# A change to a kernel

A Trainium2 kernel in Tile for eight cores. Each change is traced through the code before it is run; then its result is given, and at the end why.

## The inputs

From the reference program:

~~~python
D_MODEL = 1024
BATCH = 1
SEQ = 1024
DEPTH = 1
HEAD_DIM = 64
N_ATTN_HEADS = 8
N_KV_GROUPS = 2
HEADS_PER_GROUP = N_ATTN_HEADS // N_KV_GROUPS
ATTN_WIDTH = N_ATTN_HEADS * HEAD_DIM
CONV_WIDTH = D_MODEL - ATTN_WIDTH
KV_WIDTH = N_KV_GROUPS * HEAD_DIM
N_BRANCH = 3
CMP_BLOCK = 32
CMP_STRIDE = 16
CMP_HIDDEN = 4 * HEAD_DIM
SEL_BLOCK = 64
SEL_TOPK = 16
WINDOW = 512
Q_BLOCK = 128
CONV_K = 3
D_FF = 4 * D_MODEL
IN_WIDTH = ATTN_WIDTH + 6 * KV_WIDTH + N_BRANCH * N_ATTN_HEADS + 3 * CONV_WIDTH
EPS = 1e-6
NEG = -1e30
FORCE_BONUS = 1e4
kernel_name = "nsa_shortconv_hymba_trunk"
_drawn_inputs = setup_float32
def setup_float32(seed: int = 0) -> dict:
    key = jax.random.key(0)
    ks = jax.random.split(key, 16)
    f32 = jnp.float32
    def nrm(k, shape, scale):
        return jax.random.normal(k, shape, f32) * scale
    return {
        'x': nrm(ks[0], (BATCH, SEQ, D_MODEL), 1.0),
        'g_mix_norm': 1.0 + nrm(ks[1], (DEPTH, D_MODEL), 0.02),
        'w_in': nrm(ks[2], (DEPTH, D_MODEL, IN_WIDTH), D_MODEL ** -0.5),
        'g_q': 1.0 + nrm(ks[3], (DEPTH, HEAD_DIM), 0.02),
        'g_k': 1.0 + nrm(ks[4], (DEPTH, N_BRANCH, HEAD_DIM), 0.02),
        'pe_cmp': nrm(ks[5], (DEPTH, 2, CMP_BLOCK, HEAD_DIM), 0.1),
        'w_cmp1': nrm(ks[6], (DEPTH, 2, CMP_BLOCK * HEAD_DIM, CMP_HIDDEN), (CMP_BLOCK * HEAD_DIM) ** -0.5),
        'b_cmp1': nrm(ks[7], (DEPTH, 2, CMP_HIDDEN), 0.01),
        'w_cmp2': nrm(ks[8], (DEPTH, 2, CMP_HIDDEN, HEAD_DIM), CMP_HIDDEN ** -0.5),
        'b_cmp2': nrm(ks[9], (DEPTH, 2, HEAD_DIM), 0.01),
        'conv_w': nrm(ks[10], (DEPTH, CONV_K, CONV_WIDTH), CONV_K ** -0.5),
        'g_out': 1.0 + nrm(ks[11], (DEPTH, D_MODEL), 0.02),
        'w_o': nrm(ks[12], (DEPTH, D_MODEL, D_MODEL), (2 * DEPTH * D_MODEL) ** -0.5),
        'g_ffn_norm': 1.0 + nrm(ks[13], (DEPTH, D_MODEL), 0.02),
        'w_up': nrm(ks[14], (DEPTH, D_MODEL, D_FF), D_MODEL ** -0.5),
        'w_down': nrm(ks[15], (DEPTH, D_FF, D_MODEL), (2 * DEPTH * D_FF) ** -0.5),
    }
def setup_float32(seed=0):
    import zlib
    import numpy as np
    out = dict(_drawn_inputs(seed))
    spreads = {}
    factors = {'g_mix_norm': 2.831,
     'g_q': 8.0,
     'g_k': 8.0,
     'b_cmp1': 8.0,
     'b_cmp2': 8.0,
     'g_out': 4.544,
     'g_ffn_norm': 4.103}
    for name, (base, spread) in spreads.items():
        noise = np.random.default_rng([zlib.crc32(name.encode()), seed]).standard_normal(out[name].shape)
        drawn = base * np.exp(spread * noise) if base else spread * noise
        out[name] = __import__('jax').numpy.asarray(drawn.astype(out[name].dtype))
    for name, factor in factors.items():
        out[name] = (out[name] * factor).astype(out[name].dtype)
    return out
def setup_inputs():
    return {k: jnp.asarray(v).astype(jnp.bfloat16) for k, v in setup_float32(0).items()}
~~~

## The kernel

This version passes the check below. Parts that the changes do not touch are left out, as marked.

~~~python
import numpy as np
import ml_dtypes
import concourse.bass as bass
from concourse import mybir
from concourse.libnrt import PhysicalAddress
from concourse.replica_groups import get_dma_mask_from_physical, logical_to_physical_core_id
BF = mybir.dt.bfloat16
F16 = mybir.dt.float16
F32 = mybir.dt.float32
AF = mybir.ActivationFunctionType
ALU = mybir.AluOpType
AX = mybir.AxisListType
POOL = mybir.EngineType.Pool
NEG = -1e30
EPS = 1e-6
MS = 128.0
DBG = None
OW = (256, 256, 256, 128, 128)
PB = {"mp": 3, "sp": 2, "o": 2, "cv": 1}
def input_shard_spec():
    return {
        "w_cmp1": (None, "hbm", None, None),
        "pe_cmp": (None, "hbm", None, None),
        "b_cmp1": (None, "hbm", None),
        "w_cmp2": (None, "hbm", None, None),
        "b_cmp2": (None, "hbm", None),
        "conv_w": (None, None, "hbm"),
        "w_up": (None, None, "hbm"),
        "w_down": (None, "hbm", None),
    }
def _tables():
# ... lines 32 to 37 left out
    blk = ((k // 64) == (q // 64)).astype(np.float32)
# ... lines 39 to 41 left out
    cm = np.where((16 * n + 31 <= t) & (n < 63), 0.0, NEG).astype(ml_dtypes.bfloat16)
    aug = np.zeros((8, 7, 3136), np.float32)
# ... lines 44 to 46 left out
    for r in range(8):
# ... lines 48 to 52 left out
        for b, (lo, pos) in enumerate(((1024, tt), (2048, tt), (3072, ce))):
            w = len(pos)
            aug[r, b, lo : lo + w] = MS
# ... lines 56 to 60 left out
    return cbf, cf16, cm, aug.astype(np.float16), flag
def _phys(arm, r):
    node = int(arm) // 128
    return logical_to_physical_core_id(arm.logical - arm.logical % 8 + r, node)
def _peer(arm, r):
    p = _phys(arm, r)
    pa = PhysicalAddress.from_phys(p)
    return dict(pid=pa.pnc, routing_id=pa.rid, dma_engine_mask=get_dma_mask_from_physical(arm.pa.phys, p))
def _masks(arm, src, dests):
    m = {d: get_dma_mask_from_physical(_phys(arm, src), _phys(arm, d)) for d in dests}
    small = min(m.values(), key=lambda v: bin(v).count("1"))
    rest = {v & ~small for v in m.values()} - {0}
    if any(v != small for v in m.values()) and len(rest) == 1:
        m = {d: small if v == small else v & ~small for d, v in m.items()}
    else:
        m = {d: small for d in dests}
    return m
def _fused(cc, arm, r, moves, sem):
    masks = _masks(arm, r, {d for d, _, _ in moves})
    out = []
    for mask in sorted(set(masks.values())):
        pieces = []
        for d, dst, src in moves:
            if masks[d] == mask:
                p = _peer(arm, d)
                to = bass.Dst(dst, rid=p["routing_id"], pnc=p["pid"], write_sem=sem.sem)
                pieces.append(([bass.Src(src)], [to]))
        out.append(bass.RemoteDMATransfer(pieces=pieces, dma_engine_mask=mask))
    cc.remote_dma_fused(out)
def _fused_incs(arm, r, group):
    return sum(bin(_masks(arm, q, group)[r]).count("1") for q in group)
def _incs(arm, senders):
    return sum(bin(get_dma_mask_from_physical(_phys(arm, r), arm.pa.phys)).count("1") for r in senders)
def kernel(tc, ins, outs):
# ... lines 95 to 102 left out
    qa = pid // 2
    sh = pid % 2
    def rsqrt(eng, out, in_, scale):
        nc.scalar.activation(out, in_, AF.Ln, bias=eps_t[0 : out.shape[0], :], scale=scale)
        nc.scalar.activation(out, out, AF.Exp, scale=-0.5)
    from contextlib import ExitStack
    with ExitStack() as es:
        sb = es.enter_context(tc.sbuf_pool(name="sb", bufs=1))
        wk = es.enter_context(tc.sbuf_pool(name="wk", bufs=2))
        ps = es.enter_context(tc.psum_pool(name="ps", bufs=2))
        def T(shape, dt, name, tag=None):
            return sb.tile(shape, dt, name=name, tag=tag or name)
        def bank(name, tag, shape=(128, 512), dt=F32):
            return ps.tile(list(shape), dt, name=name, tag=tag, bufs=PB[tag])
        def dump(name, ap):
            if DBG is None:
                return
            DBG[name] = 1
            d = nc.dram_tensor("dbg_" + name, list(ap.shape), ap.dtype)
            nc.sync.dma_start(out=d.ap() if hasattr(d, "ap") else d[:], in_=ap)
        xt = T([128, 2, 1024], BF, "xt")
        xh = T([18, 1024], BF, "xh")
        xo = T([128, 1024], BF, "xo")
        wq = T([128, 8, 256], BF, "wq")
        wkk = T([128, 8, 2, 64], BF, "wkk")
        wv = T([128, 8, 140], BF, "wv")
        wc = T([128, 8, 128], BF, "wc")
        wcv = T([128, 8, 3, 256], BF, "wcv", tag="tg_wcv")
        cbf = T([128, 384], BF, "cbf")
        cf = T([128, 256], F16, "cf")
        cm = T([64, 1024], BF, "cm")
# ... lines 134 to 136 left out
        w1 = T([128, 16, 256], BF, "w1", tag="tg_w1")
        w2 = T([128, 2, 64], BF, "w2")
# ... lines 139 to 141 left out
        Qa = T([71, 1024], F16, "Qa")
        Ks = T([71, 1024], F16, "Ks")
        Kw = T([71, 1024], F16, "Kw")
        Kc = T([71, 64], F16, "Kc")
        V = T([128, 8, 2, 65], BF, "V")
        Vc = T([64, 65], BF, "Vc")
        G = T([128, 8, 3], F32, "G")
        cmp_in = T([64, 8, 16], F32, "cmp_in")
# ... lines 150 to 156 left out
        ident = cbf[:, 0:128]
        idf = cf[:, 0:128]
        blk = cf[:, 128:256]
        x_d = ins["x"][0]
        wi = ins["w_in"][0].rearrange("(k p) f -> p k f", p=128)
# ... lines 162 to 166 left out
        nc.sync.dma_start(out=xh[0:2, :], in_=x_d[bass.ds((qa * 256 + 1022) % 1024, 2), :])
        nc.sync.dma_start(out=xh[2:18, :], in_=x_d[bass.ds((qa * 256 + 256) % 1024, 16), :])
# ... lines 169 to 173 left out
        aug = d_aug[bass.ds(pid, 1)].rearrange("o p f -> (o p) f")
# ... lines 175 to 178 left out
        nc.sync.dma_start(out=wc[:], in_=wi[:, :, bass.ds(sh * 128 + 512, 128)])
        nc.sync.dma_start(out=w1[:], in_=ins["w_cmp1"][0, 0].rearrange("(i p) h -> p i h", p=128))
        nc.sync.dma_start(out=Kc[64:71, :], in_=aug[:, 3072:3136])
        nc.scalar.dma_start(out=cbf[:], in_=d_cbf[:, :])
        nc.scalar.dma_start(out=cf[:], in_=d_cf16[:, :])
        def rowA(n, src):
            k = src.shape[0]
            nc.gpsimd.dma_start(out=vecA[n : n + k, 0 : src.shape[1]], in_=src)
        def row(n, src, c0=0):
            k = src.shape[0]
            nc.gpsimd.dma_start(out=vecB[n : n + k, c0 : c0 + src.shape[1]], in_=src)
# ... lines 190 to 215 left out
        cc = es.enter_context(
            tc.collective(
                replica_groups=groups,
                shared_outs=[
                    t[:] for t in (Qa, Ks, Kw, V, G, cmp_in, cvT, at, h2p, prt, *ogs)
                ],
# ... lines 222 to 224 left out
        S_QK, S_V, S_CMP, S_CV, S_AT, S_H2 = cc.sems[:6]
        S_PR = cc.sems[7 : 7 + len(OW)]
        S_OUT = cc.sems[7 + len(OW) :]
# ... lines 228 to 230 left out
        def load_conv(src):
            nc.vector.tensor_copy(wcv[0:1, 0, :, 0:1], src.unsqueeze(1).to_broadcast([1, 3, 1]))
            for i in range(3):
                nc.sync.dma_start(out=wcv[:, :, i, :], in_=wi[:, :, bass.ds(sh * 256 + 1304 + 512 * i, 256)])
        def load_wo(src):
            nc.gpsimd.tensor_copy(wo[0:1, 0:8:4, 0:1], src.unsqueeze(1).to_broadcast([1, 2, 1]))
            nc.gpsimd.tensor_copy(wo[64:65, 0, 0:1], src)
            for s in range(2):
                nc.sync.dma_start(
                    out=wo[64 * s : 64 * s + 64, 0:4, :],
                    in_=wo_d[256 * s : 256 * s + 256, :].rearrange("(a d) f -> d a f", d=64),
                )
            nc.sync.dma_start(out=wo[:, 4:8, :], in_=wo_d[512:1024, :].rearrange("(k p) f -> p k f", p=128))
            nc.sync.dma_start(out=xo[:], in_=x_d[bass.ds(pid * 128, 128), :])
        def load_up(eng, src, i0, i1):
            eng.tensor_copy(
                wup[0:1, 0, 256 * i0 : 256 * i1 : 256], src.to_broadcast([1, i1 - i0])
            )
            for i in range(i0, i1):
                nc.sync.dma_start(out=wup[:, :, 256 * i : 256 * i + 256], in_=wu_d[:, :, 256 * i : 256 * i + 256])
        def load_down(src):
            nc.gpsimd.tensor_copy(wdn[0:1, 0:16:2, 0:1], src.unsqueeze(1).to_broadcast([1, 8, 1]))
            for i in range(8):
                nc.sync.dma_start(out=wdn[:, 2 * i : 2 * i + 2, :], in_=wd_d[:, 2 * i : 2 * i + 2, :])
# ... lines 255 to 260 left out
        ss = T([128, 3], F32, "ss")
        rs = T([128, 3], F32, "rs")
        junk = T([128, 2, 1024], BF, "junk")
        hn = T([128, 2, 1024], F16, "hn", tag="tg_hn")
        hh = T([18, 1024], F16, "hh")
        hT = T([128, 8, 274], F16, "hT")
        g_mix = vA[:, 0:8].unsqueeze(2)
        nc.scalar.activation(junk[:, 0, :], xt[:, 0, :], AF.Square, accum_out=ss[:, 0:1])
        nc.vector.scalar_tensor_tensor(
            junk[:, 1, :], xt[:, 1, :], 1.0, xt[:, 1, :], ALU.mult, ALU.mult, accum_out=ss[:, 1:2]
        )
        for t in range(2):
# ... lines 273 to 277 left out
            ts = slice(2 + 128 * t, 130 + 128 * t)
# ... lines 279 to 293 left out
        QT = T([128, 2, 256], F16, "QT")
        KT = T([128, 256], F16, "KT")
        for m in (0, 1, 2):
# ... lines 297 to 300 left out
            sq = wk.tile([128, 256], BF, name="sq")
# ... lines 302 to 304 left out
            rq = wk.tile([128, 256], F32, name="rq")
# ... lines 306 to 315 left out
        vB = T([128, 41], F32, "vB")
# ... lines 317 to 344 left out
        for arm in tc.SwitchCoreId([POOL]):
# ... lines 346 to 365 left out
            )
            cc.wait_inc(S_QK, 2 * _fused_incs(arm, r, mine), acquire=[Ks[:], Kw[:], Qa[:]])
            cc.wait_inc(S_V, _fused_incs(arm, r, mine), acquire=[V[:], G[:]])
        load_conv(KT[0:1, 0:1])
        zc = bank("zc", "mp")
        for k in range(8):
            nc.tensor.matmul(zc[:, 0:272], wc[:, k, :], hT[:, k, 2:274], start=(k == 0), stop=(k == 7))
        B = T([128, 3, 272], F16, "B")
        nc.gpsimd.memset(B[:], 0.0)
        for g in range(2):
            nc.vector.tensor_copy(B[0:64, g, :], zc[64 * g : 64 * g + 64, 0:272])
            nc.vector.tensor_copy(B[64:128, g, 0:271], zc[64 * g : 64 * g + 64, 1:272])
        nc.vector.tensor_copy(B[:, 2, 0:32].rearrange("p (i u) -> p i u", u=2)[:, :, 0], vB[:, 25:41])
        hd = bank("hd", "mp", (128, 2, 3, 16))
# ... lines 380 to 388 left out
        b1 = T([128, 2], F32, "b1")
        nc.vector.tensor_tensor(b1[:], hd[:, :, 2, 0], vB[:, 22:24], ALU.add)
        y = T([128, 2, 32], F32, "y")
        y2 = T([128, 2, 32], F32, "y2")
        gl = T([128, 2, 32], BF, "gl")
# ... lines 394 to 407 left out
        cp = bank("cp", "cv")
        for j in range(2):
            nc.tensor.matmul(cp[0:64, 0:32], w2[:, j, :], gl[:, j, :], start=(j == 0), stop=(j == 1))
        csrc = T([64, 4, 2, 16], F32, "csrc")
# ... lines 412 to 418 left out
        inc = cc.remote_dma_broadcast_einops(
            cmp_in[:],
            csrc[:].rearrange("p a g n -> p (a g) n"),
            remote_sem=S_CMP,
            rearrange="R p S f -> S p R f",
        )
        cc.wait_inc(S_CMP, inc, acquire=[cmp_in[:]])
        load_wo(cmp_in[0:1, 0, 0:1])
        load_up(nc.gpsimd, cmp_in[0:1, 0, 0:1], 0, 4)
        ci = cmp_in[:].rearrange("p (a s) n -> p a s n", s=2)
        ksq = T([64, 64], BF, "ksq")
        nc.scalar.activation(ksq[:].rearrange("p (a n) -> p a n", a=4), ci[:, :, 0, :], AF.Square)
        kcp = bank("kcp", "cv")
        nc.tensor.matmul(kcp[0:64, 0:64], blk[0:64, 0:64], ksq[:], start=True, stop=True)
        kcr = T([64, 64], F32, "kcr")
        rsqrt(None, kcr[:], kcp[0:64, 0:64], 1.0 / 64)
        gk0 = T([64, 1], F32, "gk0")
# ... lines 436 to 444 left out
        vcb = T([64, 64], BF, "vcb")
        nc.vector.tensor_copy(vcb[:].rearrange("p (a n) -> p a n", a=4), ci[:, :, 1, :])
        vcp = bank("vcp", "cv", (128, 1024), BF)
# ... lines 448 to 456 left out
        M_c = cbf[:, 128:256]
        M_f = cbf[:, 256:384]
        osb = T([128, 8, 64], BF, "osb")
        def qk(out, i, kt, s0, s1, win, first=True):
            n = 128 * (s1 - s0)
            masks = []
            if s1 == i + 1:
                masks.append((n - 128, M_c))
            if win and i >= 4 and s0 == i - 4:
                masks.append((0, M_f))
            nc.tensor.matmul(
                out[:, 0:n], Qa[:, 128 * i : 128 * i + 128], kt[:, 128 * s0 : 128 * s1], start=first, stop=not masks
            )
            for mi, (c0, mk) in enumerate(masks):
                nc.tensor.matmul(out[:, c0 : c0 + 128], mk, ident, start=False, stop=(mi == len(masks) - 1))
        def max_pass(c, tiles):
            st = T([128, 2, 3, 2], F32, f"st{c}")
            nc.vector.memset(st[:], -3e38)
            for ti, i in enumerate(tiles):
                n = i + 1
                if n <= 2:
                    mp = bank("mp", "mp")
                    for b, kt in enumerate((Ks, Kw)):
                        qk(mp[:, 128 * n * b : 128 * n * (b + 1)], i, kt, 0, n, b == 1)
                    nc.vector.tensor_reduce(
                        st[:, ti, 0:2, 0],
                        mp[:, 0 : 256 * n].rearrange("p (b k) -> p b k", b=2),
                        axis=AX.X,
                        op=ALU.max,
                    )
                    continue
                for b, (kt, lo) in enumerate(((Ks, 0), (Kw, max(0, i - 4)))):
                    cuts = list(range(lo, n, 4))
                    for si, s0 in enumerate(cuts):
                        s1 = min(n, s0 + 4)
                        mp = bank("mp", "mp")
                        qk(mp, i, kt, s0, s1, b == 1)
                        nc.vector.tensor_reduce(
                            st[:, ti, b, si : si + 1], mp[:, 0 : 128 * (s1 - s0)], axis=AX.X, op=ALU.max
                        )
            t0 = tiles[0]
            mc = bank("mc", "mp", (128, 2, 64))
            for ti, i in enumerate(tiles):
                nc.tensor.matmul(mc[:, ti, :], Qa[:, 128 * i : 128 * i + 128], Kc[:], start=True, stop=False)
                nc.tensor.matmul(
                    mc[:, ti, :], cm[:, 128 * i : 128 * i + 128], ident[0:64, 0:64], start=False, stop=True
                )
            nc.vector.tensor_reduce(st[:, :, 2, 0:1], mc[:], axis=AX.X, op=ALU.max)
            nc.vector.tensor_scalar(st[:, :, 2, 0:1], st[:, :, 2, 0:1], -8e6, None, ALU.max)
            mx = T([128, 2, 3], F32, f"mx{c}")
            nc.vector.tensor_tensor(mx[:].unsqueeze(3), st[:, :, :, 0:1], st[:, :, :, 1:2], ALU.max)
            mh = T([128, 2, 3], F16, f"mh{c}")
            nc.vector.tensor_scalar(mh[:], mx[:], -1.0 / MS, None, ALU.mult)
            mt = bank("mt", "mp")
            for ti in range(2):
                nc.tensor.matmul(mt[64:67, 128 * ti : 128 * ti + 128], mh[:, ti, :], idf, start=True, stop=True)
            nc.scalar.activation(Qa[64:67, 128 * t0 : 128 * t0 + 256], mt[64:67, 0:256], AF.Copy)
        def exp_pass(c, tiles):
            t0, t1 = tiles[0], tiles[1]
            q0c = 128 * t0
            o = bank("o", "o", (128, 3, 2, 65))
            segs = [(0, 0, t0, t1 + 1)]
            for b in (2, 1):
                for kb in range(max(0, t0 - 4) if b == 2 else 0, t1 + 1):
                    segs.append((b, kb, max(kb, t0), (min(kb + 5, t1 + 1) if b == 2 else t1 + 1)))
            groups_ = []
            for sg in segs:
                n = 128 * (sg[3] - sg[2])
                if not groups_ or groups_[-1][0] + n > 512 or groups_[-1][1][-1][0] == 0:
                    groups_.append([0, []])
                groups_[-1][1].append(sg)
                groups_[-1][0] += n
            first = True
            for gi, (tot, gs) in enumerate(groups_):
                sp = bank("sp", "sp")
                P = wk.tile([128, 512], BF, name="P", bufs=4)
                c0 = 0
                for si, (b, kb, i0, i1) in enumerate(gs):
                    n = 128 * (i1 - i0)
                    if b == 0:
                        nc.tensor.matmul(sp[0:64, 0:n], Kc[:], Qa[:, 128 * i0 : 128 * i1], start=True, stop=False)
                        nc.tensor.matmul(
                            sp[0:64, 0:n], ident[0:64, 0:64], cm[:, 128 * i0 : 128 * i1], start=False, stop=True
                        )
                    else:
                        kt = Kw if b == 2 else Ks
                        masks = []
                        if i0 == kb:
                            masks.append((0, M_c))
                        if b == 2 and i1 == kb + 5:
                            masks.append((n - 128, M_f))
                        nc.tensor.matmul(
                            sp[:, c0 : c0 + n],
                            kt[:, 128 * kb : 128 * kb + 128],
                            Qa[:, 128 * i0 : 128 * i1],
                            start=True,
                            stop=not masks,
                        )
                        for mi, (m0, mk) in enumerate(masks):
                            nc.tensor.matmul(
                                sp[:, c0 + m0 : c0 + m0 + 128], ident, mk, start=False, stop=(mi == len(masks) - 1)
                            )
                    c0 += n
                np_ = 64 if gs[0][0] == 0 else 128
                nc.scalar.activation(P[0:np_, 0:tot], sp[0:np_, 0:tot], AF.Exp)
                c0 = 0
                for si, (b, kb, i0, i1) in enumerate(gs):
                    for i in range(i0, i1):
                        last = gi == len(groups_) - 1 and si == len(gs) - 1 and i == i1 - 1
                        rhs = Vc[:] if b == 0 else V[:, kb, 2 - b if b == 2 else 0, :]
                        if b == 2:
                            rhs = V[:, kb, 1, :]
                        nc.tensor.matmul(
                            o[:, b, i - t0, :],
                            P[0:np_, c0 + 128 * (i - i0) : c0 + 128 * (i - i0) + 128],
                            rhs,
                            start=first,
                            stop=last,
                        )
                        first = False
                    c0 += 128 * (i1 - i0)
            rc = T([128, 3, 2], F32, f"rc{c}")
            nc.vector.tensor_scalar(rc[:].unsqueeze(3), o[:, :, :, 64:65], 1e-30, None, ALU.max)
            nc.vector.reciprocal(rc[:], rc[:])
            nc.vector.tensor_tensor(rc[:], rc[:], G[:, t0 : t0 + 2, :].rearrange("p t b -> p b t"), ALU.mult)
            acc = wk.tile([128, 3, 2, 64], F32, name="acc")
            nc.vector.tensor_tensor(
                acc[:], o[:, :, :, 0:64], rc[:].unsqueeze(3).to_broadcast([128, 3, 2, 64]), ALU.mult
            )
            nc.vector.tensor_tensor(acc[:, 0], acc[:, 0], acc[:, 1], ALU.add)
            nc.vector.tensor_tensor(osb[:, t0 : t0 + 2, :], acc[:, 0], acc[:, 2], ALU.add)
        CH = [(6, 7), (4, 5), (2, 3), (0, 1)]
        max_pass(0, CH[0])
        max_pass(1, CH[1])
        exp_pass(0, CH[0])
        cvs = T([128, 2, 2, 128], BF, "cvs")
        for j in range(2):
            zs = []
            for i in range(3):
                z = bank("zcv", "cv")
                for k in range(8):
                    nc.tensor.matmul(
                        z[:, 0:258], wcv[:, k, i, 128 * j : 128 * j + 128], hT[:, k, 0:258], start=(k == 0), stop=(k == 7)
                    )
                zt = wk.tile([128, 258], F32, name=f"zt{i}", bufs=1)
                nc.scalar.activation(zt[:], z[:, 0:258], AF.Copy)
                zs.append(zt)
            zh, zg, zb = zs
            nc.gpsimd.tensor_tensor(zh[:], zg[:], zh[:], ALU.mult)
            ws = []
            for t in range(3):
                wt = wk.tile([128, 256], F32, name=f"cw{t}", bufs=1)
                nc.scalar.activation(
                    wt[:], zh[:, t : t + 256], AF.Copy, scale=vB[:, 16 + 2 * t + j : 17 + 2 * t + j]
                )
                ws.append(wt)
            v0 = ws[0]
            nc.gpsimd.tensor_tensor(v0[:], v0[:], ws[1][:], ALU.add)
            nc.gpsimd.tensor_tensor(v0[:], v0[:], ws[2][:], ALU.add)
            nc.gpsimd.tensor_tensor(
                cvs[:, :, j, :],
                zb[:, 2:258].rearrange("p (s t) -> p s t", s=2),
                v0[:].rearrange("p (s t) -> p s t", s=2),
                ALU.mult,
            )
        dump("cvs", cvs[:])
        for arm in tc.SwitchCoreId([POOL]):
            r = arm.logical % 8
            s = r % 2
            for j in (s, 1 - s):
                cc.remote_dma(cvT[:, 2 * s : 2 * s + 2, :], cvs[:, j], remote_sem=S_CV, **_peer(arm, r - s + j))
            cc.wait_inc(S_CV, _incs(arm, [r, r ^ 1]), acquire=[cvT[:]])
        max_pass(2, CH[2])
        exp_pass(1, CH[1])
        max_pass(3, CH[3])
        exp_pass(2, CH[2])
        exp_pass(3, CH[3])
        dump("osb", osb[:])
        inc = cc.remote_dma_broadcast_einops(
            at[:], osb[:], remote_sem=S_AT, rearrange="R p S f -> S p R f"
        )
        cc.wait_inc(S_AT, inc, acquire=[at[:]])
        load_up(nc.gpsimd, at[0:1, 0, 0:1], 4, 8)
        csq = T([128, 4, 128], BF, "csq")
# ... lines 641 to 676 left out
        xf = T([128, 1024], F32, "xf", tag="tg_xf")
# ... lines 678 to 703 left out
        for side, src in enumerate((h2, h2p)):
            aa = actb[:, side]
            actT.append(aa)
            for f4 in range(4):
# ... lines 708 to 718 left out
                rl = wk.tile([128, 4, 128], BF, name="rl")
                nc.scalar.activation(rl[:], up[:], AF.Relu)
                nc.vector.tensor_tensor(aa[:, 4 * f4 : 4 * f4 + 4, :], rl[:], rl[:], ALU.mult)
        NC_ = len(OW)
        offs = [sum(OW[:i]) for i in range(NC_)]
        def down_pair(i):
            cs = slice(offs[i], offs[i] + OW[i])
            dn = bank("dn", "sp")
            for k in range(16):
                nc.tensor.matmul(dn[:, 0 : OW[i]], actT[1][:, k, :], wdn[:, k, cs], start=(k == 0), stop=(k == 15))
            nc.scalar.activation(psrc[:, cs], dn[:, 0 : OW[i]], AF.Copy)
            for arm in tc.SwitchCoreId([POOL]):
                r = arm.logical % 8
                cc.remote_dma(prt[:, cs], psrc[:, cs], remote_sem=S_PR[i], **_peer(arm, r ^ 1))
                cc.wait_inc(S_PR[i], _incs(arm, [r ^ 1]), acquire=[prt[:, cs]])
# ... lines 734 to 755 left out
~~~

## The check

Each version is built for the chip and then run in the instruction-level simulator with its race detector on. The run must end, and the outputs must be finite and agree with the reference within bounds. A version can fail by a data race, a semaphore race, a deadlock, NaN or inf, wrong values, a read of memory that it has not written, or a refusal by the build. The simulator fills memory that was never written with NaN and refuses most reads of bytes that still belong to an earlier tile. Tile gives a tile its slot at its first write; tiles of one tag take their slots in the order in which the code first writes them, while other ready work may be reordered; a deadlock over slots is found when the kernel is built. The race detector takes semaphore waits and drains, with what follows from them, as order. Queue order serves between TensorE's matmuls and transposes, except in the row-tile case below; on another engine it does not order a compute instruction's write after an earlier compute instruction's read, whatever the distance. It also counts as data races, when nothing orders them, two engines on one PSUM bank and 32-partition quadrant, reads included; two matmuls from different row tiles of one tiling mode into one bank and quadrant; and two Pool instructions in which different Q7 cores both read or both write the same 16 partitions, the cores being counted from each operand's start partition. A wait on an engine's compute instruction covers its earlier compute instructions. Most reads of SBUF or PSUM bytes last written under another tensor's name are refused, padding included.

## Change 1, to the kernel above

~~~diff
--- before.py
+++ after.py
@@ -52,7 +52,8 @@
         aug[r, 6, :1024] = -sl * (tt % 128)
         for b, (lo, pos) in enumerate(((1024, tt), (2048, tt), (3072, ce))):
             w = len(pos)
-            aug[r, b, lo : lo + w] = MS
+            if b < 2:
+                aug[r, b, lo : lo + w] = MS
             aug[r, 3, lo : lo + w] = sl * 128 * (pos // 128)
             aug[r, 4, lo : lo + w] = sl * (pos % 128)
             aug[r, 5:7, lo : lo + w] = 1.0
@@ -164,20 +165,20 @@
         for t in range(2):
             nc.sync.dma_start(out=xt[:, t, :], in_=x_d[bass.ds(qa * 256 + 128 * t, 128), :])
         nc.sync.dma_start(out=wq[:], in_=wi[:, :, bass.ds(sh * 256, 256)])
-        nc.sync.dma_start(out=xh[0:2, :], in_=x_d[bass.ds((qa * 256 + 1022) % 1024, 2), :])
-        nc.sync.dma_start(out=xh[2:18, :], in_=x_d[bass.ds((qa * 256 + 256) % 1024, 16), :])
         for i, t in ((0, wkk), (1, wv)):
             for j in range(2):
                 dst = wkk[:, :, j, :] if i == 0 else wv[:, :, 64 * j : 64 * j + 64]
                 nc.sync.dma_start(out=dst, in_=wi[:, :, bass.ds(sh * 64 + 768 + 128 * (i + 2 * j), 64)])
         nc.sync.dma_start(out=wv[:, :, 128:140], in_=wi[:, :, bass.ds(sh * 12 + 1280, 12)])
+        nc.sync.dma_start(out=xh[0:2, :], in_=x_d[bass.ds((qa * 256 + 1022) % 1024, 2), :])
+        nc.sync.dma_start(out=xh[2:18, :], in_=x_d[bass.ds((qa * 256 + 256) % 1024, 16), :])
         aug = d_aug[bass.ds(pid, 1)].rearrange("o p f -> (o p) f")
         nc.sync.dma_start(out=Ks[64:71, :], in_=aug[:, 1024:2048])
         nc.sync.dma_start(out=Qa[64:71, :], in_=aug[:, 0:1024])
         nc.sync.dma_start(out=Kw[64:71, :], in_=aug[:, 2048:3072])
         nc.sync.dma_start(out=flag[:], in_=d_flag[bass.ds(pid, 1)].rearrange("o p f -> (o p) f"))
-        nc.sync.dma_start(out=wc[:], in_=wi[:, :, bass.ds(sh * 128 + 512, 128)])
-        nc.sync.dma_start(out=w1[:], in_=ins["w_cmp1"][0, 0].rearrange("(i p) h -> p i h", p=128))
+        for i in range(3):
+            nc.sync.dma_start(out=wcv[:, :, i, :], in_=wi[:, :, bass.ds(sh * 256 + 1304 + 512 * i, 256)])
         nc.sync.dma_start(out=Kc[64:71, :], in_=aug[:, 3072:3136])
         nc.scalar.dma_start(out=cbf[:], in_=d_cbf[:, :])
         nc.scalar.dma_start(out=cf[:], in_=d_cf16[:, :])
@@ -228,10 +229,11 @@
         wo_d = ins["w_o"][0]
         wu_d = ins["w_up"][0].rearrange("(k p) f -> p k f", p=128)
         wd_d = ins["w_down"][0].rearrange("(k p) f -> p k f", p=128)
-        def load_conv(src):
-            nc.vector.tensor_copy(wcv[0:1, 0, :, 0:1], src.unsqueeze(1).to_broadcast([1, 3, 1]))
-            for i in range(3):
-                nc.sync.dma_start(out=wcv[:, :, i, :], in_=wi[:, :, bass.ds(sh * 256 + 1304 + 512 * i, 256)])
+        def load_cmp(src):
+            nc.vector.tensor_copy(wc[0:1, 0, 0:1], src)
+            nc.vector.tensor_copy(w1[0:1, 0, 0:1], src)
+            nc.sync.dma_start(out=wc[:], in_=wi[:, :, bass.ds(sh * 128 + 512, 128)])
+            nc.sync.dma_start(out=w1[:], in_=ins["w_cmp1"][0, 0].rearrange("(i p) h -> p i h", p=128))
         def load_wo(src):
             nc.gpsimd.tensor_copy(wo[0:1, 0:8:4, 0:1], src.unsqueeze(1).to_broadcast([1, 2, 1]))
             nc.gpsimd.tensor_copy(wo[64:65, 0, 0:1], src)
@@ -258,7 +260,7 @@
         nc.vector.tensor_copy(vA[:], vps[:, 0:10])
         gq8 = T([128, 1], F32, "gq8")
         nc.vector.tensor_scalar(gq8[:], vA[:, 8:9], 0.125, None, ALU.mult)
-        ss = T([128, 3], F32, "ss")
+        ss = T([128, 4], F32, "ss")
         rs = T([128, 3], F32, "rs")
         junk = T([128, 2, 1024], BF, "junk")
         hn = T([128, 2, 1024], F16, "hn", tag="tg_hn")
@@ -266,15 +268,20 @@
         hT = T([128, 8, 274], F16, "hT")
         g_mix = vA[:, 0:8].unsqueeze(2)
         nc.scalar.activation(junk[:, 0, :], xt[:, 0, :], AF.Square, accum_out=ss[:, 0:1])
+        nc.scalar.activation(junk[:, 1, 0:512], xt[:, 1, 0:512], AF.Square, accum_out=ss[:, 1:2])
         nc.vector.scalar_tensor_tensor(
-            junk[:, 1, :], xt[:, 1, :], 1.0, xt[:, 1, :], ALU.mult, ALU.mult, accum_out=ss[:, 1:2]
-        )
+            junk[:, 1, 512:1024], xt[:, 1, 512:1024], 1.0, xt[:, 1, 512:1024], ALU.mult, ALU.mult, accum_out=ss[:, 3:4]
+        )
+        nc.vector.tensor_tensor(ss[:, 1:2], ss[:, 1:2], ss[:, 3:4], ALU.add)
         for t in range(2):
             rsqrt(None, rs[:, t : t + 1], ss[:, t : t + 1], 1.0 / 1024)
             nc.vector.tensor_scalar(hn[:, t, :], xt[:, t, :], rs[:, t : t + 1], None, ALU.mult)
             tp = bank(f"tp{t}", "mp", (128, 8, 128), F16)
             for k in range(8):
                 nc.tensor.transpose(tp[:, k, :], hn[:, t, 128 * k : 128 * k + 128], idf)
+            wb = bank("wb", "sp")
+            for i in range(5):
+                nc.tensor.matmul(wb[:], idf, hn[:, t, 0:512], start=True, stop=True)
             ts = slice(2 + 128 * t, 130 + 128 * t)
             nc.vector.tensor_tensor(
                 hT[:, 0:5, ts], tp[:, 0:5, :], g_mix[:, 0:5].to_broadcast([128, 5, 128]), ALU.mult
@@ -366,94 +373,7 @@
             )
             cc.wait_inc(S_QK, 2 * _fused_incs(arm, r, mine), acquire=[Ks[:], Kw[:], Qa[:]])
             cc.wait_inc(S_V, _fused_incs(arm, r, mine), acquire=[V[:], G[:]])
-        load_conv(KT[0:1, 0:1])
-        zc = bank("zc", "mp")
-        for k in range(8):
-            nc.tensor.matmul(zc[:, 0:272], wc[:, k, :], hT[:, k, 2:274], start=(k == 0), stop=(k == 7))
-        B = T([128, 3, 272], F16, "B")
-        nc.gpsimd.memset(B[:], 0.0)
-        for g in range(2):
-            nc.vector.tensor_copy(B[0:64, g, :], zc[64 * g : 64 * g + 64, 0:272])
-            nc.vector.tensor_copy(B[64:128, g, 0:271], zc[64 * g : 64 * g + 64, 1:272])
-        nc.vector.tensor_copy(B[:, 2, 0:32].rearrange("p (i u) -> p i u", u=2)[:, :, 0], vB[:, 25:41])
-        hd = bank("hd", "mp", (128, 2, 3, 16))
-        for j in range(2):
-            for i in range(16):
-                nc.tensor.matmul(
-                    hd[:, j],
-                    w1[:, i, 128 * j : 128 * j + 128],
-                    B[:, :, 2 * i : 2 * i + 241 : 16],
-                    start=(i == 0),
-                    stop=(i == 15),
-                )
-        b1 = T([128, 2], F32, "b1")
-        nc.vector.tensor_tensor(b1[:], hd[:, :, 2, 0], vB[:, 22:24], ALU.add)
-        y = T([128, 2, 32], F32, "y")
-        y2 = T([128, 2, 32], F32, "y2")
-        gl = T([128, 2, 32], BF, "gl")
-        nc.vector.tensor_tensor(
-            y[:],
-            hd[:, :, 0:2, :].rearrange("p j g n -> p j (g n)"),
-            b1[:].unsqueeze(2).to_broadcast([128, 2, 32]),
-            ALU.add,
-        )
-        nc.vector.tensor_tensor(y2[:], y[:], y[:], ALU.mult)
-        nc.vector.tensor_scalar(y2[:], y2[:], 0.044715, 1.0, ALU.mult, ALU.add)
-        nc.vector.tensor_tensor(y2[:], y2[:], y[:], ALU.mult)
-        nc.vector.tensor_scalar(y2[:], y2[:], -1.5957691216057308, 80.0, ALU.mult, ALU.min)
-        nc.scalar.activation(y2[:], y2[:], AF.Exp)
-        nc.vector.tensor_scalar(y2[:], y2[:], 1.0, None, ALU.add)
-        nc.vector.reciprocal(y2[:], y2[:])
-        nc.vector.tensor_tensor(gl[:], y[:], y2[:], ALU.mult)
-        cp = bank("cp", "cv")
-        for j in range(2):
-            nc.tensor.matmul(cp[0:64, 0:32], w2[:, j, :], gl[:, j, :], start=(j == 0), stop=(j == 1))
-        csrc = T([64, 4, 2, 16], F32, "csrc")
-        nc.vector.tensor_scalar(
-            csrc[:],
-            cp[0:64, 0:32].rearrange("p (g n) -> p g n", g=2).unsqueeze(1).to_broadcast([64, 4, 2, 16]),
-            vB[0:64, 24:25],
-            None,
-            ALU.add,
-        )
-        inc = cc.remote_dma_broadcast_einops(
-            cmp_in[:],
-            csrc[:].rearrange("p a g n -> p (a g) n"),
-            remote_sem=S_CMP,
-            rearrange="R p S f -> S p R f",
-        )
-        cc.wait_inc(S_CMP, inc, acquire=[cmp_in[:]])
-        load_wo(cmp_in[0:1, 0, 0:1])
-        load_up(nc.gpsimd, cmp_in[0:1, 0, 0:1], 0, 4)
-        ci = cmp_in[:].rearrange("p (a s) n -> p a s n", s=2)
-        ksq = T([64, 64], BF, "ksq")
-        nc.scalar.activation(ksq[:].rearrange("p (a n) -> p a n", a=4), ci[:, :, 0, :], AF.Square)
-        kcp = bank("kcp", "cv")
-        nc.tensor.matmul(kcp[0:64, 0:64], blk[0:64, 0:64], ksq[:], start=True, stop=True)
-        kcr = T([64, 64], F32, "kcr")
-        rsqrt(None, kcr[:], kcp[0:64, 0:64], 1.0 / 64)
-        gk0 = T([64, 1], F32, "gk0")
-        nc.vector.tensor_copy(gk0[:], vB[64:128, 24:25])
-        nc.vector.scalar_tensor_tensor(
-            Kc[0:64, :].rearrange("p (a n) -> p a n", a=4),
-            ci[:, :, 0, :],
-            gk0[:],
-            kcr[:].rearrange("p (a n) -> p a n", a=4),
-            ALU.mult,
-            ALU.mult,
-        )
-        vcb = T([64, 64], BF, "vcb")
-        nc.vector.tensor_copy(vcb[:].rearrange("p (a n) -> p a n", a=4), ci[:, :, 1, :])
-        vcp = bank("vcp", "cv", (128, 1024), BF)
-        nc.tensor.transpose(vcp[0:64, 0:64], vcb[:], ident[0:64, 0:64])
-        nc.vector.memset(Vc[:, 64:65], 1.0)
-        nc.vector.tensor_copy(Vc[:, 0:64], vcp[0:64, 0:64])
-        dump("Kc", Kc[0:64, :])
-        dump("Vc", Vc[:])
-        dump("Qa", Qa[0:64, :])
-        dump("Ks", Ks[0:64, :])
-        dump("V", V[:])
-        dump("G", G[:])
+        load_cmp(KT[0:1, 0:1])
         M_c = cbf[:, 128:256]
         M_f = cbf[:, 256:384]
         osb = T([128, 8, 64], BF, "osb")
@@ -470,7 +390,7 @@
             for mi, (c0, mk) in enumerate(masks):
                 nc.tensor.matmul(out[:, c0 : c0 + 128], mk, ident, start=False, stop=(mi == len(masks) - 1))
         def max_pass(c, tiles):
-            st = T([128, 2, 3, 2], F32, f"st{c}")
+            st = T([128, 2, 2, 2], F32, f"st{c}")
             nc.vector.memset(st[:], -3e38)
             for ti, i in enumerate(tiles):
                 n = i + 1
@@ -495,34 +415,69 @@
                             st[:, ti, b, si : si + 1], mp[:, 0 : 128 * (s1 - s0)], axis=AX.X, op=ALU.max
                         )
             t0 = tiles[0]
-            mc = bank("mc", "mp", (128, 2, 64))
-            for ti, i in enumerate(tiles):
-                nc.tensor.matmul(mc[:, ti, :], Qa[:, 128 * i : 128 * i + 128], Kc[:], start=True, stop=False)
-                nc.tensor.matmul(
-                    mc[:, ti, :], cm[:, 128 * i : 128 * i + 128], ident[0:64, 0:64], start=False, stop=True
-                )
-            nc.vector.tensor_reduce(st[:, :, 2, 0:1], mc[:], axis=AX.X, op=ALU.max)
-            nc.vector.tensor_scalar(st[:, :, 2, 0:1], st[:, :, 2, 0:1], -8e6, None, ALU.max)
-            mx = T([128, 2, 3], F32, f"mx{c}")
+            mx = T([128, 2, 2], F32, f"mx{c}")
             nc.vector.tensor_tensor(mx[:].unsqueeze(3), st[:, :, :, 0:1], st[:, :, :, 1:2], ALU.max)
             mh = T([128, 2, 3], F16, f"mh{c}")
-            nc.vector.tensor_scalar(mh[:], mx[:], -1.0 / MS, None, ALU.mult)
+            nc.gpsimd.memset(mh[:], 0.0)
+            nc.vector.tensor_scalar(mh[:, :, 0:2], mx[:], -1.0 / MS, None, ALU.mult)
             mt = bank("mt", "mp")
             for ti in range(2):
                 nc.tensor.matmul(mt[64:67, 128 * ti : 128 * ti + 128], mh[:, ti, :], idf, start=True, stop=True)
             nc.scalar.activation(Qa[64:67, 128 * t0 : 128 * t0 + 256], mt[64:67, 0:256], AF.Copy)
+        ac = T([128, 8, 64], F32, "ac", tag="wkk")
+        def cmp_pass():
+            mc = bank("mc", "mp", (128, 8, 64))
+            for i in range(8):
+                nc.tensor.matmul(mc[:, i, :], Qa[:, 128 * i : 128 * i + 128], Kc[:], start=True, stop=False)
+                nc.tensor.matmul(
+                    mc[:, i, :], cm[:, 128 * i : 128 * i + 128], ident[0:64, 0:64], start=False, stop=True
+                )
+            sc = T([128, 8], F32, "sc")
+            nc.vector.tensor_reduce(sc[:], mc[:], axis=AX.X, op=ALU.max)
+            mhc = T([128, 8], F16, "mhc")
+            nc.vector.tensor_scalar(mhc[:], sc[:], -8e6, -1.0 / MS, ALU.max, ALU.mult)
+            msr = T([1, 64], F16, "msr")
+            nc.vector.memset(msr[:], MS)
+            Qm = T([1, 1024], F16, "Qm", tag="xh")
+            for h in range(2):
+                mt = bank("mt2", "mp")
+                for i in range(4):
+                    nc.tensor.matmul(
+                        mt[0:1, 128 * i : 128 * i + 128], mhc[:, 4 * h + i : 4 * h + i + 1], idf, start=True, stop=True
+                    )
+                hs = slice(512 * h, 512 * h + 512)
+                nc.scalar.activation(Qm[:, hs], mt[0:1, :], AF.Copy)
+                sp = bank("sp", "sp")
+                nc.tensor.matmul(sp[0:64, :], Kc[:], Qa[:, hs], start=True, stop=False)
+                nc.tensor.matmul(sp[0:64, :], ident[0:64, 0:64], cm[:, hs], start=False, stop=False)
+                nc.tensor.matmul(sp[0:64, :], msr[:], Qm[:, hs], start=False, stop=True)
+                P = wk.tile([128, 512], BF, name="P", bufs=4)
+                nc.scalar.activation(P[0:64, :], sp[0:64, :], AF.Exp)
+                o = bank("oc", "cv", (128, 4, 65))
+                for i in range(4):
+                    nc.tensor.matmul(o[:, i, :], P[0:64, 128 * i : 128 * i + 128], Vc[:], start=True, stop=True)
+                rc = T([128, 4], F32, f"rcc{h}")
+                nc.vector.tensor_scalar(rc[:].unsqueeze(2), o[:, :, 64:65], 1e-30, None, ALU.max)
+                nc.vector.reciprocal(rc[:], rc[:])
+                nc.vector.tensor_tensor(rc[:], rc[:], G[:, 4 * h : 4 * h + 4, 0], ALU.mult)
+                nc.vector.tensor_tensor(
+                    ac[:, 4 * h : 4 * h + 4, :],
+                    o[:, :, 0:64],
+                    rc[:].unsqueeze(2).to_broadcast([128, 4, 64]),
+                    ALU.mult,
+                )
         def exp_pass(c, tiles):
             t0, t1 = tiles[0], tiles[1]
             q0c = 128 * t0
-            o = bank("o", "o", (128, 3, 2, 65))
-            segs = [(0, 0, t0, t1 + 1)]
-            for b in (2, 1):
-                for kb in range(max(0, t0 - 4) if b == 2 else 0, t1 + 1):
-                    segs.append((b, kb, max(kb, t0), (min(kb + 5, t1 + 1) if b == 2 else t1 + 1)))
+            o = bank("o", "o", (128, 2, 2, 65))
+            segs = []
+            for b in (1, 0):
+                for kb in range(max(0, t0 - 4) if b else 0, t1 + 1):
+                    segs.append((b, kb, max(kb, t0), (min(kb + 5, t1 + 1) if b else t1 + 1)))
             groups_ = []
             for sg in segs:
                 n = 128 * (sg[3] - sg[2])
-                if not groups_ or groups_[-1][0] + n > 512 or groups_[-1][1][-1][0] == 0:
+                if not groups_ or groups_[-1][0] + n > 512:
                     groups_.append([0, []])
                 groups_[-1][1].append(sg)
                 groups_[-1][0] += n
@@ -533,67 +488,57 @@
                 c0 = 0
                 for si, (b, kb, i0, i1) in enumerate(gs):
                     n = 128 * (i1 - i0)
-                    if b == 0:
-                        nc.tensor.matmul(sp[0:64, 0:n], Kc[:], Qa[:, 128 * i0 : 128 * i1], start=True, stop=False)
+                    kt = (Ks, Kw)[b]
+                    masks = []
+                    if i0 == kb:
+                        masks.append((0, M_c))
+                    if b == 1 and i1 == kb + 5:
+                        masks.append((n - 128, M_f))
+                    nc.tensor.matmul(
+                        sp[:, c0 : c0 + n],
+                        kt[:, 128 * kb : 128 * kb + 128],
+                        Qa[:, 128 * i0 : 128 * i1],
+                        start=True,
+                        stop=not masks,
+                    )
+                    for mi, (m0, mk) in enumerate(masks):
                         nc.tensor.matmul(
-                            sp[0:64, 0:n], ident[0:64, 0:64], cm[:, 128 * i0 : 128 * i1], start=False, stop=True
+                            sp[:, c0 + m0 : c0 + m0 + 128], ident, mk, start=False, stop=(mi == len(masks) - 1)
                         )
-                    else:
-                        kt = Kw if b == 2 else Ks
-                        masks = []
-                        if i0 == kb:
-                            masks.append((0, M_c))
-                        if b == 2 and i1 == kb + 5:
-                            masks.append((n - 128, M_f))
-                        nc.tensor.matmul(
-                            sp[:, c0 : c0 + n],
-                            kt[:, 128 * kb : 128 * kb + 128],
-                            Qa[:, 128 * i0 : 128 * i1],
-                            start=True,
-                            stop=not masks,
-                        )
-                        for mi, (m0, mk) in enumerate(masks):
-                            nc.tensor.matmul(
-                                sp[:, c0 + m0 : c0 + m0 + 128], ident, mk, start=False, stop=(mi == len(masks) - 1)
-                            )
                     c0 += n
-                np_ = 64 if gs[0][0] == 0 else 128
-                nc.scalar.activation(P[0:np_, 0:tot], sp[0:np_, 0:tot], AF.Exp)
+                nc.scalar.activation(P[:, 0:tot], sp[:, 0:tot], AF.Exp)
                 c0 = 0
                 for si, (b, kb, i0, i1) in enumerate(gs):
                     for i in range(i0, i1):
-                        last = gi == len(groups_) - 1 and si == len(gs) - 1 and i == i1 - 1
-                        rhs = Vc[:] if b == 0 else V[:, kb, 2 - b if b == 2 else 0, :]
-                        if b == 2:
-                            rhs = V[:, kb, 1, :]
                         nc.tensor.matmul(
                             o[:, b, i - t0, :],
-                            P[0:np_, c0 + 128 * (i - i0) : c0 + 128 * (i - i0) + 128],
-                            rhs,
+                            P[:, c0 + 128 * (i - i0) : c0 + 128 * (i - i0) + 128],
+                            V[:, kb, b, :],
                             start=first,
-                            stop=last,
+                            stop=(gi == len(groups_) - 1 and si == len(gs) - 1 and i == i1 - 1),
                         )
                         first = False
                     c0 += 128 * (i1 - i0)
-            rc = T([128, 3, 2], F32, f"rc{c}")
+            rc = T([128, 2, 2], F32, f"rc{c}")
             nc.vector.tensor_scalar(rc[:].unsqueeze(3), o[:, :, :, 64:65], 1e-30, None, ALU.max)
             nc.vector.reciprocal(rc[:], rc[:])
-            nc.vector.tensor_tensor(rc[:], rc[:], G[:, t0 : t0 + 2, :].rearrange("p t b -> p b t"), ALU.mult)
-            acc = wk.tile([128, 3, 2, 64], F32, name="acc")
+            nc.vector.tensor_tensor(rc[:], rc[:], G[:, t0 : t0 + 2, 1:3].rearrange("p t b -> p b t"), ALU.mult)
+            acc = wk.tile([128, 2, 2, 64], F32, name="acc")
             nc.vector.tensor_tensor(
-                acc[:], o[:, :, :, 0:64], rc[:].unsqueeze(3).to_broadcast([128, 3, 2, 64]), ALU.mult
-            )
-            nc.vector.tensor_tensor(acc[:, 0], acc[:, 0], acc[:, 1], ALU.add)
-            nc.vector.tensor_tensor(osb[:, t0 : t0 + 2, :], acc[:, 0], acc[:, 2], ALU.add)
+                acc[:], o[:, :, :, 0:64], rc[:].unsqueeze(3).to_broadcast([128, 2, 2, 64]), ALU.mult
+            )
+            def finish():
+                nc.vector.tensor_tensor(acc[:, 0], acc[:, 0], ac[:, t0 : t0 + 2, :], ALU.add)
+                nc.vector.tensor_tensor(osb[:, t0 : t0 + 2, :], acc[:, 0], acc[:, 1], ALU.add)
+            return finish
         CH = [(6, 7), (4, 5), (2, 3), (0, 1)]
         max_pass(0, CH[0])
         max_pass(1, CH[1])
-        exp_pass(0, CH[0])
         cvs = T([128, 2, 2, 128], BF, "cvs")
         for j in range(2):
             zs = []
             for i in range(3):
-                z = bank("zcv", "cv")
+                z = bank("zcv", "o")
                 for k in range(8):
                     nc.tensor.matmul(
                         z[:, 0:258], wcv[:, k, i, 128 * j : 128 * j + 128], hT[:, k, 0:258], start=(k == 0), stop=(k == 7)
@@ -626,11 +571,101 @@
             for j in (s, 1 - s):
                 cc.remote_dma(cvT[:, 2 * s : 2 * s + 2, :], cvs[:, j], remote_sem=S_CV, **_peer(arm, r - s + j))
             cc.wait_inc(S_CV, _incs(arm, [r, r ^ 1]), acquire=[cvT[:]])
+        zc = bank("zc", "sp")
+        for k in range(8):
+            nc.tensor.matmul(zc[:, 0:272], wc[:, k, :], hT[:, k, 2:274], start=(k == 0), stop=(k == 7))
+        B = T([128, 3, 272], F16, "B")
+        nc.gpsimd.memset(B[:], 0.0)
+        for g in range(2):
+            nc.scalar.activation(B[0:64, g, :], zc[64 * g : 64 * g + 64, 0:272], AF.Copy)
+            nc.scalar.activation(B[64:128, g, 0:271], zc[64 * g : 64 * g + 64, 1:272], AF.Copy)
+        nc.vector.tensor_copy(B[:, 2, 0:32].rearrange("p (i u) -> p i u", u=2)[:, :, 0], vB[:, 25:41])
+        hd = bank("hd", "sp", (128, 2, 3, 16))
+        for j in range(2):
+            for i in range(16):
+                nc.tensor.matmul(
+                    hd[:, j],
+                    w1[:, i, 128 * j : 128 * j + 128],
+                    B[:, :, 2 * i : 2 * i + 241 : 16],
+                    start=(i == 0),
+                    stop=(i == 15),
+                )
+        b1 = T([128, 2], F32, "b1")
+        nc.vector.tensor_tensor(b1[:], hd[:, :, 2, 0], vB[:, 22:24], ALU.add)
+        y = T([128, 2, 32], F32, "y")
+        y2 = T([128, 2, 32], F32, "y2")
+        gl = T([128, 2, 32], BF, "gl")
+        nc.vector.tensor_tensor(
+            y[:],
+            hd[:, :, 0:2, :].rearrange("p j g n -> p j (g n)"),
+            b1[:].unsqueeze(2).to_broadcast([128, 2, 32]),
+            ALU.add,
+        )
+        nc.vector.tensor_tensor(y2[:], y[:], y[:], ALU.mult)
+        nc.vector.tensor_scalar(y2[:], y2[:], 0.044715, 1.0, ALU.mult, ALU.add)
+        nc.vector.tensor_tensor(y2[:], y2[:], y[:], ALU.mult)
+        nc.vector.tensor_scalar(y2[:], y2[:], -1.5957691216057308, 80.0, ALU.mult, ALU.min)
+        nc.scalar.activation(y2[:], y2[:], AF.Exp)
+        nc.vector.tensor_scalar(y2[:], y2[:], 1.0, None, ALU.add)
+        nc.vector.reciprocal(y2[:], y2[:])
+        nc.vector.tensor_tensor(gl[:], y[:], y2[:], ALU.mult)
+        cp = bank("cp", "cv")
+        for j in range(2):
+            nc.tensor.matmul(cp[0:64, 0:32], w2[:, j, :], gl[:, j, :], start=(j == 0), stop=(j == 1))
+        csrc = T([64, 4, 2, 16], F32, "csrc")
+        nc.vector.tensor_scalar(
+            csrc[:],
+            cp[0:64, 0:32].rearrange("p (g n) -> p g n", g=2).unsqueeze(1).to_broadcast([64, 4, 2, 16]),
+            vB[0:64, 24:25],
+            None,
+            ALU.add,
+        )
+        inc = cc.remote_dma_broadcast_einops(
+            cmp_in[:],
+            csrc[:].rearrange("p a g n -> p (a g) n"),
+            remote_sem=S_CMP,
+            rearrange="R p S f -> S p R f",
+        )
+        cc.wait_inc(S_CMP, inc, acquire=[cmp_in[:]])
+        load_wo(cmp_in[0:1, 0, 0:1])
+        load_up(nc.gpsimd, cmp_in[0:1, 0, 0:1], 0, 4)
+        ci = cmp_in[:].rearrange("p (a s) n -> p a s n", s=2)
+        ksq = T([64, 64], BF, "ksq")
+        nc.scalar.activation(ksq[:].rearrange("p (a n) -> p a n", a=4), ci[:, :, 0, :], AF.Square)
+        kcp = bank("kcp", "cv")
+        nc.tensor.matmul(kcp[0:64, 0:64], blk[0:64, 0:64], ksq[:], start=True, stop=True)
+        kcr = T([64, 64], F32, "kcr")
+        rsqrt(None, kcr[:], kcp[0:64, 0:64], 1.0 / 64)
+        gk0 = T([64, 1], F32, "gk0")
+        nc.vector.tensor_copy(gk0[:], vB[64:128, 24:25])
+        nc.vector.scalar_tensor_tensor(
+            Kc[0:64, :].rearrange("p (a n) -> p a n", a=4),
+            ci[:, :, 0, :],
+            gk0[:],
+            kcr[:].rearrange("p (a n) -> p a n", a=4),
+            ALU.mult,
+            ALU.mult,
+        )
+        vcb = T([64, 64], BF, "vcb")
+        nc.vector.tensor_copy(vcb[:].rearrange("p (a n) -> p a n", a=4), ci[:, :, 1, :])
+        vcp = bank("vcp", "cv", (128, 1024), BF)
+        nc.tensor.transpose(vcp[0:64, 0:64], vcb[:], ident[0:64, 0:64])
+        nc.vector.memset(Vc[:, 64:65], 1.0)
+        nc.vector.tensor_copy(Vc[:, 0:64], vcp[0:64, 0:64])
+        dump("Kc", Kc[0:64, :])
+        dump("Vc", Vc[:])
+        dump("Qa", Qa[0:64, :])
+        dump("Ks", Ks[0:64, :])
+        dump("V", V[:])
+        dump("G", G[:])
+        fin = exp_pass(0, CH[0])
         max_pass(2, CH[2])
-        exp_pass(1, CH[1])
+        cmp_pass()
+        fin()
+        exp_pass(1, CH[1])()
         max_pass(3, CH[3])
-        exp_pass(2, CH[2])
-        exp_pass(3, CH[3])
+        exp_pass(2, CH[2])()
+        exp_pass(3, CH[3])()
         dump("osb", osb[:])
         inc = cc.remote_dma_broadcast_einops(
             at[:], osb[:], remote_sem=S_AT, rearrange="R p S f -> S p R f"
@@ -674,7 +709,7 @@
         x2b, psrc = xps[:, 0], xps[:, 1]
         h2 = T([128, 8, 128], BF, "h2")
         hp = bank("hp", "mp", (128, 8, 128), BF)
-        xf = T([128, 1024], F32, "xf", tag="tg_xf")
+        xf = T([128, 1024], F32, "xf", tag="wq")
         for h in range(2):
             pa = bank(f"pa{h}", "o")
             for c in range(2):
~~~

### Trace

1. The hunks in order.
   - `_tables`: the `MS` row is written only for `b < 2`, so Kc's row 66 becomes zero.
   - Loads: the `xh` loads move later. `wcv` loads at the start, and `wc` and `w1` leave the start.
   - `load_conv` becomes `load_cmp`, which seeds and loads `wc` and `w1`.
   - `ss` gets four columns, and the second sum of squares is split between ScalarE and VectorE.
   - `wb`: five unread matmuls per `t`, tag "sp".
   - The compressed-key block moves after the convolution. `zc` and `hd` go to "sp", and ScalarE fills `B`.
   - `max_pass` keeps two branches. New `cmp_pass` brings `ac` (tag "wkk"), `Qm` (tag "xh"), `mc`, `mt2` ("mp") and `oc` ("cv").
   - `exp_pass` keeps two branches and returns `finish`. `zcv` goes to "o".
   - `xf` takes tag "wq".

2. Does Kc still read the right augmented rows? `aug = np.zeros(...)` leaves Kc row 66 zero, and rows 64 and 65 were already zero over columns 3072 to 3135. `aug[r, 3, ...]`, `aug[r, 4, ...]` and `aug[r, 5:7, ...]` stay in the loop. Kc times Qa therefore ignores Qa rows 64 to 66, whatever finite values `max_pass` has put there. That matters because `cmp_pass` runs after passes 0, 1 and 2 but before pass 3. `_tables` is partly left out; the printed lines give zero here.

3. Is the maximum still subtracted from the compressed scores? `mhc` is max(sc, -8e6) times -1/128. A fully masked query gives 62500, which fits float16. The product `msr` times `Qm`, 128 times -max/128, is added by a third matmul with `start=False`. A masked entry is -1e30 + 8e6, whose exp is 0. The row sum is then clamped to 1e-30 and 0 is multiplied by a finite number, so nothing turns to NaN.

4. PSUM flags in `cmp_pass`. `mc` is 8*64*4 = 2048 bytes, one bank. For i=0, 3 and 7 the pair start=True, start=False is adjacent, so the next clear of the bank's bits hits only closed groups; the Trainium skill's PSUM page says `first_mm` clears bits and not data. `mt2` has four single matmuls covering columns 0 to 511, all of which ScalarE reads. `oc` has four single matmuls, 4*65*4 = 1040 bytes. `sp[0:64, :]` is one group of three.

5. Do those three matmuls come from different row tiles? K is 71, 64 and 1, and every operand starts at partition 0. The row position is 0 each time, only the tile height differs, and the race rule names different row tiles of one tiling mode. There is no pair at two row positions here.

6. Branch indices in `exp_pass`. Before, b=2 took Kw and V slot 1, and b=1 took Ks and V slot 0. Now `kt = (Ks, Kw)[b]` and `V[:, kb, b, :]` match that with b=1 and b=0. `G[:, t0 : t0 + 2, 1:3]` gives gate 1 to Ks and gate 2 to Kw, and `G[..., 0]` goes to `cmp_pass`. For tiles (6, 7) the window runs kb=2..7: kb=2 has i0=6, i1=7 and M_f at column 0; kb=3 has n=256 and M_f at 128; kb=6 has M_c at 0; kb=7 has i0=7 and M_c. The first matmul into `o` clears the bank, and each later region finds its bits clear and overwrites. `o[:, b, i - t0, :]` is first reached by every (b, ti), since tiles 6 and 7 both occur in each branch.

7. `mh` now has three columns with two written by VectorE. `nc.gpsimd.memset(mh[:], 0.0)` fills all of it first, and Tile orders the overlap. Row 66 of Qa becomes 0, against zero rows in Ks and Kw. The `st` and `mx` shapes agree: [128,2,2,2] and [128,2,2].

8. Slots reused under one tag. `wkk` is 8*2*64*2 = 2048 bytes and `ac` 8*64*4 = 2048. `xh` is 1024*2 and `Qm` 1024*2. `wq` is 8*256*2 = 4096 and `xf` 1024*4. The old tiles are loaded at the start for the normalisation and projections, and the new ones are first written in attention or later. Is any new tile read under stale bytes? `ac` columns 0:4 and 4:8 are written by h=0 and h=1, all before `fin()`. `Qm[:, hs]` is written by ScalarE just before its matmul.

9. `tg_w1` and `tg_wcv`. `w1` is still read for the last time by the `hd` matmuls before `load_wo`. `wcv` is now written at the start and last read before the compressed block. Other tiles of these tags stand in lines left out. In the printed part no tile with either tag is first written between the old and new positions, so the order of first writes there is unchanged.

10. PSUM slots, 3+2+2+1 = 8. "cv" holds one bank: `cp`, `kcp`, `vcp`, `oc`, `oc`, each evacuated without needing a later one. `zcv` (six tiles) precedes `exp_pass(0)`'s `o` in "o", and each goes away with its own ScalarE copy. In the printed lines the order in "sp" up to `cmp_pass` is `wb`, `zc`, `hd`, the groups of pass 0, then `cmp_pass`. `wb` has no reader, and its release needs only its matmuls. `mc` is freed by its reduction before `mt2` needs more.

11. Does the deferred `finish` block anything? `acc` from `exp_pass(0)` keeps one of two slots until `fin()`, which precedes `exp_pass(1)`. Its bank `o` is freed by the multiplication into `acc`, which does not wait for `cmp_pass`. This does not close a cycle.

12. Collectives. Pool now waits on S_CV before it sends S_CMP; formerly the reverse. Every core sends its CV pieces, which need only `cvs`, before that wait, so no core's CV send depends on another's CMP. The counts are unchanged: `_incs(arm, [r, r ^ 1])` and `inc`. The semaphores differ, each with one waited use printed. `load_wo` and `load_up` still follow the `cmp_in` wait. The memset of `B` and the `mh` memset for tiles (2, 3) sit on the same queue; the first precedes the CMP send, and the second feeds only work that no CMP send needs.

13. `load_cmp`: two VectorE copies of `KT[0:1, 0:1]` into [1,1] views, then DMAs over the whole tiles. Tile orders each write after the copy. `KT` is written in the projection loop.

14. Normalisation. ScalarE accumulates columns 0:512 of `junk[:, 1]` into `ss[:, 1:2]`, VectorE columns 512:1024 into `ss[:, 3:4]`, and the sum goes back to column 1 before `rsqrt`. The outputs are disjoint and the accumulators F32. `wb` reads `hn[:, t, 0:512]`, written the line before, with 512 F32 output columns.

15. `B` from ScalarE: `zc[64g:64g+64]` goes to partitions 0 or 64, all quadrant starts. The Trainium skill gives ScalarE PSUM reads, and its output is in SBUF. Column 271 of the upper half stays zero from the memset, and the largest index read is 30+240 = 270.

16. Space: `tg_xf` drops 4 KiB in the printed code. The additions are `msr` (128 bytes) and a few tiny tiles, so the sum needs no closer look.

17. No fault was found. The riskiest new access is `cmp_pass` reading all of Qa while pass 3 has yet to write rows 64:67 of columns 0:256; `if b < 2:` makes those rows irrelevant to Kc, and Tile orders the later write after the read. What remains open is the order of tiles under `tg_wcv` in unseen lines. The forecast is a pass.

Verdict before the run: it passes the check (chance of passing: 82 in 100).

### Result

The version passed the check.

## Why change 1 passed

A near version read memory that it had not written, or went out of bounds:

~~~text
concourse.bass_interp.WorkerFailure: Worker process crashed during simulation: 1 (exit code 1), 2 (exit code 1), 3 (exit code 1), 4 (exit code 1), 5 (exit code 1), 6 (exit code 1), 7 (exit code 1), 8 (exit code 1)
Worker 1 raised RuntimeError: Attempt to read data for sbuf tensor ac_2926 (id: 66) accessed memory that's potentially conflicting with
- wkk_110 (line 115, id: 10)
(The other workers' errors are in this exception's `raised`, and on stderr.)
~~~

From that version to this one:

~~~diff
--- before.py
+++ after.py
@@ -528,6 +528,8 @@
                 acc[:], o[:, :, :, 0:64], rc[:].unsqueeze(3).to_broadcast([128, 2, 2, 64]), ALU.mult
             )
-            nc.vector.tensor_tensor(acc[:, 0], acc[:, 0], ac[:, t0 : t0 + 2, :], ALU.add)
-            nc.vector.tensor_tensor(osb[:, t0 : t0 + 2, :], acc[:, 0], acc[:, 1], ALU.add)
+            def finish():
+                nc.vector.tensor_tensor(acc[:, 0], acc[:, 0], ac[:, t0 : t0 + 2, :], ALU.add)
+                nc.vector.tensor_tensor(osb[:, t0 : t0 + 2, :], acc[:, 0], acc[:, 1], ALU.add)
+            return finish
         CH = [(6, 7), (4, 5), (2, 3), (0, 1)]
         max_pass(0, CH[0])
@@ -657,11 +659,12 @@
         dump("V", V[:])
         dump("G", G[:])
-        exp_pass(0, CH[0])
+        fin = exp_pass(0, CH[0])
         max_pass(2, CH[2])
         cmp_pass()
-        exp_pass(1, CH[1])
+        fin()
+        exp_pass(1, CH[1])()
         max_pass(3, CH[3])
-        exp_pass(2, CH[2])
-        exp_pass(3, CH[3])
+        exp_pass(2, CH[2])()
+        exp_pass(3, CH[3])()
         dump("osb", osb[:])
         inc = cc.remote_dma_broadcast_einops(
~~~

The change holds because no tile placed in a reused slot is read before it is written. The place nearest to breaking was `ac`, declared as `ac = T([128, 8, 64], F32, "ac", tag="wkk")`, so it takes over the bytes of `wkk`. Its only writer is `cmp_pass`, at `ac[:, 4 * h : 4 * h + 4, :]` for h = 0 and 1.

In the near version `exp_pass(0, CH[0])` stood before `cmp_pass()` and itself ran `nc.vector.tensor_tensor(acc[:, 0], acc[:, 0], ac[:, t0 : t0 + 2, :], ALU.add)` with t0 = 6. That read columns 6 and 7 of `ac` before any write, while the bytes still belonged to `wkk`. The message names exactly this pair, `ac_2926` against `wkk_110`.

Here that addition sits inside `finish()`, and `fin()` is called after `cmp_pass()`. The later passes call their `finish` at once, but `cmp_pass` has then written all eight columns. Tile derives a dependence on an earlier write, and none existed in the near version. The deciding rule comes from the stated check and the message: most reads of bytes that still belong to an earlier tile are refused, this one of `ac` among them.

On a chip. No chip run of this version is shown, and a pass in the simulator leaves that open.

The trace in hindsight. The forecast was right. Step 8 decided it, with "all before `fin()`", and step 11 checked that the delay blocks no slot. Step 17 ranked Qa's rows 64:67 as the riskiest access, whereas the near version's failure was in `ac`.

Step 12 is false in "Pool now waits on S_CV before it sends S_CMP": `wait_inc` by default executes nothing and holds no engine; later uses of `cvT` wait for the count. Its conclusion survives.

Step 14 is inexact in "written the line before": the transposes into `tp` stand between the write of `hn` and the `wb` matmuls, which changes nothing. Step 2 leaned on row 66 and the unseen parts of `_tables`. Steps 9 and 17 left the order under `tg_wcv` and `tg_w1` in unseen lines open; the pass settles that for the simulator.

To carry over. When a tile reuses another's slot and a new function is its only writer, check that every read, including one inside an earlier-called helper, is issued after that function's call.
